# A change to a kernel

A Trainium2 kernel in raw Bass. Each change is traced through the code before it is run; then its result is given, and at the end why.

## The inputs

From the reference program:

~~~python
D_MODEL = 1024
BATCH = 1
SEQ = 256
DEPTH = 2
D_MIX = D_MODEL
GROUP_W = D_MIX // 4
ROPE_THETA = 500000.0
NORM_EPS = 1e-6
Q_BLOCK = 128
NEG = -1e30
FORCE = 1e4
F32 = jnp.float32
MLA_HEADS = 4
MLA_NOPE = 64
MLA_ROPE = 32
MLA_V = GROUP_W // MLA_HEADS
MLA_Q_RANK = 192
MLA_KV_RANK = 128
NSA_HEADS = 4
NSA_HD = GROUP_W // NSA_HEADS
NSA_ROT = NSA_HD // 4
CMP_STRIDE = 16
CMP_LEN = 2 * CMP_STRIDE
SEL_LEN = 64
SEL_TOPN = 16
WINDOW = 512
LRU_W = GROUP_W
LRU_BLOCKS = 4
LRU_BW = LRU_W // LRU_BLOCKS
LRU_C = 8.0
CONV_W = 4
SSD_HEADS = 4
SSD_HD = GROUP_W // SSD_HEADS
SSD_GROUPS = 2
SSD_STATE = 128
SSD_CHUNK = 128
SSD_DI = SSD_HEADS * SSD_HD
SSD_XBC = SSD_DI + 2 * SSD_GROUPS * SSD_STATE
MLA_COLS = MLA_Q_RANK + MLA_KV_RANK + MLA_ROPE
NSA_COLS = NSA_HEADS * NSA_HD + 6 * NSA_HD + 3 * NSA_HEADS
LRU_COLS = 2 * LRU_W
SSD_COLS = SSD_DI + SSD_XBC + SSD_HEADS
IN_COLS = MLA_COLS + NSA_COLS + LRU_COLS + SSD_COLS
D_FF = 3584
N_EXPERTS = 8
TOP_K = 2
~~~

The reference program's inputs, by name, type and shape:

~~~text
x: float32 [1, 256, 1024]
positions: int32 [256]
norm_mix: float32 [2, 1024]
w_in: float32 [2, 1024, 2544]
mla_q_norm: float32 [2, 192]
mla_w_uq: float32 [2, 192, 384]
mla_kv_norm: float32 [2, 128]
mla_w_ukv: float32 [2, 128, 512]
nsa_cmp_pe: float32 [2, 2, 32, 64]
nsa_w_cmp: float32 [2, 2, 2048, 64]
lru_conv_w: float32 [2, 4, 256]
lru_conv_b: float32 [2, 256]
lru_w_gate: float32 [2, 2, 4, 64, 64]
lru_b_gate: float32 [2, 2, 256]
lru_lambda: float32 [2, 256]
ssd_conv_w: float32 [2, 4, 768]
ssd_conv_b: float32 [2, 768]
ssd_dt_bias: float32 [2, 4]
ssd_a_log: float32 [2, 4]
ssd_d: float32 [2, 4]
group_norm: float32 [2, 4, 256]
w_out: float32 [2, 1024, 1024]
norm_ffn: float32 [2, 1024]
ffn_w_gate: float32 [1, 1024, 3584]
ffn_w_up: float32 [1, 1024, 3584]
ffn_w_down: float32 [1, 3584, 1024]
moe_router: float32 [1, 1024, 8]
moe_w_gate: float32 [1, 8, 1024, 3584]
moe_w_up: float32 [1, 8, 1024, 3584]
moe_w_down: float32 [1, 8, 3584, 1024]
norm_final: float32 [1024]
~~~

## The kernel

This version passes the check below. Parts that the changes do not touch are left out, as marked.

~~~python
from contextlib import ExitStack
import numpy as np
import concourse.bass as bass
from concourse import mybir
F32 = mybir.dt.float32
F32R = mybir.dt.float32r
I32 = mybir.dt.int32
U32 = mybir.dt.uint32
ALU = mybir.AluOpType
ACT = mybir.ActivationFunctionType
AX = mybir.AxisListType
P = 128
# ... lines 13 to 16 left out
QK = NOPE + ROPE
HD, NROT, NH = 64, 16, 4
# ... lines 19 to 27 left out
def trunk(nc, x, positions, norm_mix, w_in, mla_q_norm, mla_w_uq, mla_kv_norm, mla_w_ukv, nsa_cmp_pe,
# ... lines 29 to 31 left out
    D = x.shape[2]
    S = x.shape[1]
    L = norm_mix.shape[0]
    TB = S // P
    KT = D // P
# ... lines 37 to 39 left out
    NE = moe_w_gate.shape[1]
    NC = S // CSTRIDE - 1
    O_NSA = QR + KVR + ROPE
# ... lines 43 to 59 left out
    with ctx:
        def sb(name, shape, dt=F32):
            return ctx.enter_context(nc.sbuf_tensor(name, shape, dt))
        def sem(name):
            return ctx.enter_context(nc.semaphore(name))
        ring = sb("ring", [P, RING, SLOT])
        ident = sb("ident", [P, P])
        upper = sb("upper", [P, P])
        strict = sb("strict", [P, P])
        ones = sb("ones", [P, P])
# ... lines 70 to 74 left out
        iota = sb("iota", [P, P])
        minus_half = sb("minus_half", [P, 4])
        prow = sb("prow", [P, L, P])
        par = sb("par", [P, L, P])
# ... lines 79 to 98 left out
        xres = sb("xres", [P, TB, D])
        hn = sb("hn", [P, TB, D])
        hT = sb("hT", [P, KT, S])
        stat = sb("stat", [P, 44])
        rstd = sb("rstd", [P, 44])
        flag = sb("flag", [P, 1])
# ... lines 105 to 203 left out
        xT_hi = parts("xT_hi", KT, P)
        xT_lo = parts("xT_lo", KT, P)
        xg = take(KT, P)
# ... lines 207 to 210 left out
        pick = take(TB, P)
        tokv = take(TB, 3)
        slotv = take(3)
        slot_w = take(1)
        own_row = take(1)
        spare_row = take(1)
        spare_part = take(1)
        tok_at = take(TB)
        pickT = take(TB, P)
        last_pick = parts("last_pick", TB, P)
        last_w = take(1)
        logit = take(TB, NE)
        top = take(TB, 8)
        topf = take(TB, 8)
        topw = take(4, TB)
        hot = take(2, TB, NE)
# ... lines 227 to 237 left out
        topi = sb("topi", [P, TB, 8], U32)
        steer = sb("steer", [1, 4], I32)
        row_from = sb("row_from", [P, 1], U32)
        row_to = sb("row_to", [P, 1], U32)
        normed_rows = nc.dram_tensor("normed_rows", [S, D], F32, kind="Internal").ap()
        sum_rows = nc.dram_tensor("sum_rows", [S + P, D], F32, kind="Internal").ap()
        banks = [ctx.enter_context(nc.psum_tensor(f"bank{i}", [P, 512], F32)) for i in range(8)]
# ... lines 245 to 254 left out
        ms_ready, rstd_ready = sem("ms_ready"), sem("rstd_ready")
        hn_ready, proj_done = sem("hn_ready"), sem("proj_done")
# ... lines 257 to 273 left out
        route_logits, route_diff, route_exp = sem("route_logits"), sem("route_diff"), sem("route_exp")
# ... lines 275 to 277 left out
        to_ready, hn_stored, sums_stored = sem("to_ready"), sem("hn_stored"), sem("sums_stored")
        xg_in, y_added = sem("xg_in"), sem("y_added")
        sums_in = [sem(f"sums_in{tb}") for tb in range(TB)]
        xg_done, xg_ready = sem("xg_done"), sem("xg_ready")
        xT_hi_ready, xT_lo_ready = sem("xT_hi_ready"), sem("xT_lo_ready")
        y_ready, tok_at_ready, pickT_ready = sem("y_ready"), sem("tok_at_ready"), sem("pickT_ready")
        comb_done, comb_took = sem("comb_done"), sem("comb_took")
        half_added, raw_turned = sem("half_added"), sem("raw_turned")
# ... lines 286 to 291 stand in the diff
        for name, rows in (("mix", 8), ("ffn", 8), ("grp", 8), ("lcw", 8), ("lcb", 2), ("lbg", 4), ("lam", 2),
                           ("scw", 24), ("scb", 6), ("kvn", 1), ("qn", 2)):
            PR[name] = n
            n += rows
# ... lines 296 to 298 left out
        def pcol(l, name, i=0, rows=P):
            return par[0:rows, l, PR[name] + i:PR[name] + i + 1]
# ... lines 301 to 330 left out
        def _(pe):
# ... lines 332 to 363 left out
            give(pe.transpose(b_mix[:, 0:KT], prow[0:KT, 0, :], ident[0:KT, 0:KT]), 0)
            pe.wait_ge(x_in, 16 * TB)
            mark["raw", 0] = gave[0]
# ... lines 367 to 373 left out
            for l in range(L):
                pe.transpose(b_par[:, l * P:(l + 1) * P], prow[:, l, :], ident[:, :])
            for l in range(L):
                for c in range(2):
                    at = 2 * P + (2 * l + c) * (CLEN // 2)
                    mm = pe.transpose(b_par[:, at:at + CLEN // 2], pe_row[:, l, c, :], ident[0:CLEN // 2, 0:CLEN // 2])
            mm.then_inc(par_turned, 1)
            def products3(o, x_hi, x_lo, w, start, stop, low):
                if low:
# ... lines 383 to 385 left out
            def parts_of(u0, base, at, low):
                if low:
                    pe.wait_ge(lo_ready, u0 + (at + 1))
                else:
                    pe.wait_ge(hi_ready, u0 + (at + 1))
# ... lines 391 to 398 stand in the diff
                            for k in range(4):
# ... lines 400 to 405 stand in the diff
                    mm.then_inc(units_used, 1)
                def down(c, h):
                    if h == 0:
                        pe.wait_ge(hidT_lo_ready, s0 + n * (c + 1))
                    last = c == NCH - 1 and h == 1
                    order = [(i, low, (half,)) for i in range(n) for half in range(2) for low in (False, True)] if last \
                        else [(i, low, (0, 1)) for low in (False, True) for i in range(n)]
                    for i, low, halves in order:
                        w = parts_of(u0, base, at_down(c, h), low).rearrange("p (f n) -> p f n", f=2)
                        v = (c * n + i) % 2
                        for half in halves:
                            for f in range(2):
                                t = slice((2 * h + f) * P, (2 * h + f + 1) * P)
                                mm = products3(banks[4 + 2 * i + half][:, :], hidT_hi[:, v, t],
                                               hidT_lo[:, v, t], w[:, f, half * 512:(half + 1) * 512],
                                               c == 0 and h == 0 and f == 0, last and f == 1, low)
                        if n == TB and last and low and (i, halves) != (n - 1, (1,)):
                            mm.then_inc(proj_done, 1)
                        if n == 1 and last and low and halves == (0,):
                            mm.then_inc(half_made, 1)
                    mm.then_inc(units_used, 1)
                def turn_hid(c):
                    for i in range(n):
                        v = (c * n + i) % 2
                        pe.wait_ge(hid_ready, s0 + (c * n + i + 1))
                        for f in range(FT):
                            mm = pe.transpose(banks[2 + v][:, f * P:(f + 1) * P], hid[:, v, f * P:(f + 1) * P],
                                              ident[:, :])
# ... lines 434 to 458 left out
            for l in range(L):
# ... lines 460 to 464 left out
                def by_token(p, n, first):
                    b = [bank(1), bank(1)]
                    for h in range(2):
                        for low in (False, True):
                            w = parts_of(p, p, h, low).rearrange("p (k n) -> p k n", k=4)
                            for tb in range(TB):
                                t = slice(tb * P, (tb + 1) * P)
                                for k in range(4):
                                    if first and tb == 0 and k % 2 == 0 and not low:
                                        pe.wait_ge(dve_took, mark["raw", 2 * l] + 2 * h + k // 2 + 1)
# ... lines 475 to 544 left out
                for hp in range(2):
                    b = bank(1)
                    for i in range(2):
                        c0 = O_NSA + (2 * hp + i) * HD
# ... lines 549 to 785 left out
                if l == 0:
                    assert mark["raw", 1] % 4 == 0
                    ffn(TB, BASE_FFN[0], hT_hi, hT_lo, BASE_FFN[0], 0)
            for tb in range(TB):
                for h in range(2):
                    pe.wait_ge(half_added, 8 + 2 * tb + h + 1)
                    for i in range(4):
                        d = 4 * h + i
                        mm = pe.transpose(banks[2 * tb + h][:, i * P:(i + 1) * P], xres[:, tb, d * P:(d + 1) * P],
                                          ident[:, :])
                    mm.then_inc(raw_turned, 1)
            def fill_time(times):
                for _ in range(times):
                    pe.matmul(banks[5][:, 0:2 * P], ident[:, :], cbias[:, :], start=True, stop=True)
            pe.wait_ge(router_ready, 1)
            for tb, took in ((0, raw_act), (1, raw_dve)):
                pe.wait_ge(took, 2)
                for k in range(KT):
# ... lines 804 to 810 stand in the diff
            pe.matmul(banks[1][:, NE:2 * NE], strict[:, :], sel[:, 1, :], start=False, stop=True)\
                .then_inc(ranks_done, 1)
# ... lines 813 to 826 stand in the diff
                for tb in range(TB):
                    mm = pe.matmul(banks[6][:, 0:3], pick[:, tb, :], tokv[:, tb, :], start=(tb == 0),
                                   stop=(tb == TB - 1))
                mm.then_inc(slotv_done, 1)
            def turn_tokens(jobs_before):
# ... lines 832 to 834 left out
                for d in range(KT):
                    mm = pe.transpose(banks[6 + d // 4][:, (d % 4) * P:(d % 4 + 1) * P],
                                      xg_tok[:, d * P:(d + 1) * P], ident[:, :])
                mm.then_inc(xg_done, 1)
            def gather(jobs_before):
                pe.wait_ge(slotv_took, jobs_before + 1)
                pe.wait_ge(from_ready, jobs_before + 1)
                for d in range(KT):
                    for tb in range(TB):
                        mm = pe.matmul(banks[6 + d // 4][:, (d % 4) * P:(d % 4 + 1) * P],
                                       hn[:, tb, d * P:(d + 1) * P], pick[:, tb, :], start=(tb == 0),
                                       stop=(tb == TB - 1))
                mm.then_inc(xg_done, 1)
            def combine(tb, b0):
                for half in range(2):
                    mm = pe.matmul(banks[b0 + half][:, :], pickT[:, tb, :], ysb[:, half * 512:(half + 1) * 512],
                                   start=True, stop=True)
                mm.then_inc(comb_done, 1)
            def job(j, u0, s0, spilled=None):
                first = isinstance(j, int) and j == 0
                def more(c):
# ... lines 856 to 865 left out
                    if c == 3:
                        if spilled is not None:
                            pe.wait_ge(comb_took, spilled * 2 + 2)
                        pe.wait_ge(xg_ready, j + 1)
# ... lines 870 to 888 left out
            for tb in range(TB):
                for half in range(2):
                    for y, ready in ((xT_hi, last_hi), (xT_lo, last_lo)):
                        pe.wait_ge(ready, half + 1)
# ... lines 893 to 897 left out
        def _(sp):
# ... lines 899 to 954 left out
            for tb in range(TB):
                sp.dma_start(xres[:, tb, :], x[0, tb * P:(tb + 1) * P, :]).then_inc(x_in, 16)
# ... lines 957 to 975 left out
            sp.dma_start(out[0, 0:P, :], hn[:, 0, :]).then_inc(out_stored, 16)
            for half in range(2):
                cols = slice(half * 512, (half + 1) * 512)
                sp.wait_ge(out_ready[1], half + 1)
                sp.dma_start(out[0, P:2 * P, cols], hn[:, 1, cols]).then_inc(out_stored, 16)
            sp.wait_ge(out_stored, 16 * 3)
        @block.gpsimd
        def _(pool):
            chain = [0]
            def link(ins):
                chain[0] += 1
                ins.then_inc(pool_chain, 1)
                pool.wait_ge(pool_chain, chain[0])
# ... lines 989 to 1002 left out
            for i in range(16):
                pool.memset(inv[:, i:i + 1], float(inv_freq[i])).then_inc(inv_ready, 1)
# ... lines 1005 to 1030 left out
            def roots(n, i=0, last=True):
                c0 = 4 * sets[0] + i
# ... lines 1033 to 1036 left out
                pool.tensor_tensor(rstd[:, c0:c0 + n], stat[:, c0:c0 + n], minus_half[:, 0:n], ALU.pow)\
                    .then_inc(rstd_ready, 1)
            for l in range(L):
# ... lines 1040 to 1064 left out
                roots(2, 2)
                roots(2)
                if l == 0:
                    pool.wait_ge(*filled_by[0][mark["cmp", 0] - 1])
# ... lines 1069 to 1076 stand in the diff
            def gather(jobs_before):
                pool.wait_ge(from_ready, jobs_before + 1)
                pool.indirect_dma_start(xg_tok, None, normed_rows,
                                        bass.IndirectOffsetOnAxis(ap=row_from[:, 0:1], axis=0)).then_inc(xg_in, 16)
            def add_rows(jobs_before):
                pool.wait_ge(to_ready, jobs_before + 1)
                pool.wait_ge(y_ready, jobs_before * 2 + 2)
                pool.indirect_dma_start(sum_rows, bass.IndirectOffsetOnAxis(ap=row_to[:, 0:1], axis=0), ysb[:, :],
# ... lines 1085 to 1092 left out
            for tb in range(TB):
                pool.dma_start(xres[:, tb, :], sum_rows[tb * P:(tb + 1) * P, :]).then_inc(sums_in[tb], 16)
            for tb in range(TB):
                pool.wait_ge(last_sums, tb + 1)
                pool.tensor_tensor(rstd[:, 40 + tb:41 + tb], rstd[:, 42 + tb:43 + tb], minus_half[:, 0:1], ALU.pow)\
                    .then_inc(rstd_ready, 1)
        @block.scalar
        def _(act):
            chain = [0]
            took = [0]
            def link(ins):
                chain[0] += 1
                ins.then_inc(act_chain, 1)
                act.wait_ge(act_chain, chain[0])
# ... lines 1107 to 1122 left out
            def split(p, dmas=1, n=512):
# ... lines 1124 to 1128 left out
                act.activation(dst[:, :, 0:n], slot_k(p)[:, :, 0:n], ACT.Copy).then_inc(hi_ready, 1)
            def split_turned(norm, groups=range(4)):
                l, which = divmod(norm, 2)
                c0 = PR["ffn" if which else "mix"]
                for g in groups:
                    n = mark["raw", norm] + g
                    act.wait_ge(*filled_by[0][n])
                    for k in range(2):
                        hi = act.activation(hT_hi[:, 2 * g + k, :], banks[n % 4][:, k * S:(k + 1) * S], ACT.Copy,
                                            scale=par[:, l, c0 + 2 * g + k:c0 + 2 * g + k + 1])
                    hi.then_inc(hT_hi_ready, 1)
            def ffn(n, base, u0, s0, fill0, filled0, ahead, more=None):
                landed = [0] * RING
                def split(at):
# ... lines 1143 to 1148 left out
                    act.activation(w_hi[:, (base + at) % SPLIT, :], ring[:, i, :], ACT.Copy).then_inc(hi_ready, 1)
                def turned(c):
                    for i in range(n):
                        v = (c * n + i) % 2
                        act.wait_ge(hidT_done, s0 + (c * n + i + 1))
                        act.activation(hidT_hi[:, v, :], banks[2 + v][:, :], ACT.Copy).then_inc(hidT_hi_ready, 1)
                for c in range(NCH):
# ... lines 1156 to 1164 left out
                    if c == 0 and n == TB:
                        act.wait_ge(rstd_ready, 8)
# ... lines 1167 to 1179 left out
            for l in range(L):
# ... lines 1181 to 1206 left out
                act.wait_ge(rstd_ready, 8 * l + 2)
                for unit, n in ((0, UA), (1, UB + SSD_H)):
                    split(p + 3 + 2 * unit, 1 if unit else 2, 512 if unit else UB + SSD_H)
                    split(p + 4 + 2 * unit)
                    for tb in range(TB):
                        b = filled()
                        act.activation(utok[:, tb, unit * UA:unit * UA + n], b[:, 0:n], ACT.Copy,
                                       scale=rstd[:, 20 * l + tb:20 * l + tb + 1])\
                            .then_inc(act_took, 1)
                b = filled()
                act.activation(rrow[:, :], b[:, 0:S], ACT.Copy).then_inc(act_took, 1)
# ... lines 1218 to 1232 left out
                for i in range(4):
                    b = filled()
                    act.activation(xraw[:, i, 3:3 + S], b[:, 0:S], ACT.Copy).then_inc(act_took, 1)
                for tb in range(TB):
                    b = filled()
                    act.activation(qtok[:, tb, :, :], b[:, 0:MLA_H * QK].rearrange("p (h d) -> p h d", h=MLA_H),
                                   ACT.Copy).then_inc(act_took, 1)
                    v = filled()[:, :].rearrange("p (h d) -> p h d", h=MLA_H)
                    act.activation(kcat[:, tb, :, 0:NOPE], v[:, :, 0:NOPE], ACT.Copy)
                    act.activation(vtok[:, tb, :, 0:HD], v[:, :, NOPE:], ACT.Copy).then_inc(act_took, 1)
                for hp in range(2):
                    b = filled()
                    act.activation(nqT[0:HD, 2 * hp:2 * hp + 2, :],
                                   b[0:HD, :].rearrange("p (h t) -> p h t", h=2), ACT.Copy).then_inc(act_took, 1)
# ... lines 1247 to 1278 left out
                for n in range(len(AJ) + 1):
# ... lines 1280 to 1314 left out
                    if n == 6:
                        act.wait_ge(rstd_ready, 8 * l + 4)
                        for tb in range(TB):
                            r0 = 4 * (5 * l + 2) + tb
                            e = act.activation(yn[:, 0, tb, :], oa[:, tb, :], ACT.Copy, scale=rstd[:, r0:r0 + 1])
# ... lines 1320 to 1323 left out
                    if n == 7:
                        act.wait_ge(dve_took, mark["yT", l, 0])
                        act.activation(yT_hi[:, 0:2, :], yT[:, 0:2, :], ACT.Copy).then_inc(yT_hi_ready, 1)
                    if n == 8:
                        act.wait_ge(dve_took, mark["yT", l, 2])
                        act.activation(yT_hi[:, 2:4, :], yT[:, 2:4, :], ACT.Copy).then_inc(yT_hi_ready, 1)
                        split(p + 11)
                        act.wait_ge(lru_vec, 4 * l + 4)
                        act.activation(lt1[:, :, :], lgate[:, :, :], ACT.Square, scale=GW ** -0.5).then_inc(lru_act, 1)
# ... lines 1333 to 1338 left out
                act.activation(yT_hi[:, 4:6, :], yT[:, 4:6, :], ACT.Copy).then_inc(yT_hi_ready, 1)
                split(p + 12)
                split(p + 13)
                act.wait_ge(dve_took, mark["yT", l, 1])
                act.activation(yT_hi[:, 6:8, :], yT[:, 6:8, :], ACT.Copy).then_inc(yT_hi_ready, 1)
                filled0 = list(fills)
                split(p + 14)
# ... lines 1346 to 1362 stand in the diff
                    split(p + 16)
                    ffn(TB, BASE_FFN[0], BASE_FFN[0], 0, 0, filled0, 3)
                    fills[:] = [n + 16 * FFN_SLOTS // RING for n in filled0]
            act.wait_ge(route_diff, 1)
            act.activation(topw[:, 1, :], topw[:, 0, :], ACT.Exp).then_inc(route_exp, 1)
            PER_JOB = 16 * FFN_SLOTS // RING
            def weighted_output(u0, jobs_before):
                act.wait_ge(units_used, u0)
                act.wait_ge(to_ready, jobs_before + 1)
                for half in range(2):
                    act.activation(ysb[:, half * 512:(half + 1) * 512], banks[4 + half][:, :], ACT.Copy,
                                   scale=slot_w[:, 0:1]).then_inc(y_ready, 1)
            def plain_output(u0):
                act.wait_ge(units_used, u0)
                for half in range(2):
                    act.activation(ysb[:, half * 512:(half + 1) * 512], banks[4 + half][:, :], ACT.Copy)\
                        .then_inc(y_ready, 1)
            def split_tokens(jobs_before, u_read=None):
                act.wait_ge(xg_ready, jobs_before + 1)
# ... lines 1382 to 1391 stand in the diff
                def more():
                    if spilled is None:
                        weighted_output(u0, j)
                    else:
                        plain_output(u0)
                ffn(1, BASE_FFN[1], u0, s0, j * PER_JOB, fills, ahead, more)
# ... lines 1398 to 1411 left out
            for half in range(2):
                if half == 1:
                    act.wait_ge(units_used, novf_r * FFN_SLOTS + (BASE_FFN[1] + NE * FFN_SLOTS))
                act.activation(xT_hi[:, 4 * half:4 * half + 4, :],
                               banks[4 + half][:, :].rearrange("p (k t) -> p k t", k=4), ACT.Copy,
                               scale=last_w[:, 0:1]).then_inc(last_hi, 1)
# ... lines 1418 to 1422 left out
        def _(dve):
            chain = [0]
            took = [0]
            def link(ins):
                chain[0] += 1
                ins.then_inc(dve_chain, 1)
                dve.wait_ge(dve_chain, chain[0])
# ... lines 1430 to 1439 left out
            def signal(ins, name, s):
                counts[name] = counts.get(name, 0) + 1
                ins.then_inc(s, 1)
                dve.wait_ge(s, counts[name])
# ... lines 1444 to 1488 left out
            def split_turned(norm, groups=range(4)):
                l, which = divmod(norm, 2)
                c0 = PR["ffn" if which else "mix"]
# ... lines 1492 to 1526 left out
            def ffn(n, base, u0, s0, ahead, more=None):
                def split(at):
# ... lines 1529 to 1532 left out
                    dve.tensor_tensor(w_lo[:, v, :], ring[:, (base + at) % RING, :], w_hi[:, v, :].bitcast(F32),
                                      ALU.subtract).then_inc(lo_ready, 1)
                def turned(c):
                    for i in range(n):
                        v = (c * n + i) % 2
                        dve.wait_ge(hidT_hi_ready, s0 + (c * n + i + 1))
                        dve.tensor_tensor(hidT_lo[:, v, :], banks[2 + v][:, :], hidT_hi[:, v, :].bitcast(F32),
                                          ALU.subtract).then_inc(hidT_lo_ready, 1)
                def hidden(c):
                    dve.wait_ge(units_used, u0 + (at_up(c, 1) + 1))
                    dve.wait_ge(silu_done, s0 + n * (c + 1))
                    if c == 0 and n == TB:
                        dve.wait_ge(rstd_ready, 8)
# ... lines 1546 to 1574 left out
            for l in range(L):
# ... lines 1576 to 1580 left out
                if l == 0:
# ... lines 1582 to 1589 left out
                    dve.tensor_copy(pe_t[:, :, :, :], b[:, 2 * P:2 * P + L * CLEN]
                                              .rearrange("p (l c j) -> p l c j", l=L, c=2)).then_inc(par_taken, 1)
# ... lines 1592 to 1599 left out
                dve.wait_ge(rstd_ready, 8 * l + 2)
# ... lines 1601 to 1604 left out
                if l > 0:
                    dve.wait_ge(late_in, 16 * 2)
                    link(dve.memset(router[:, KT * NE:RW + (KT - 1) * NE], 0.0))
                    gain = par[:, 1, PR["ffn"]:PR["ffn"] + KT].unsqueeze(2).broadcast_to([P, KT, NE])
# ... lines 1609 to 1636 left out
                dve.wait_ge(rstd_ready, 8 * l + 3)
# ... lines 1638 to 1656 left out
                gain = par[0:96, l, PR["qn"]:PR["qn"] + 2].unsqueeze(2).broadcast_to([96, 2, S])
# ... lines 1658 to 1666 left out
                def conv(dst, raw, w, bias_, n, lo, hi):
                    made = {}
                    for t in range(4):
                        for i in range(lo, hi):
# ... lines 1671 to 1673 left out
                            else:
                                after(made[i])
                                ins = dve.scalar_tensor_tensor(out=dst[:, i, :], in0=raw[:, i, t:t + S],
# ... lines 1677 to 1703 left out
                for half in range(2):
# ... lines 1705 to 1709 left out
                    ins = dve.tensor_tensor(cin[r, :, :, :], src, pos, ALU.add)
# ... lines 1711 to 1713 left out
                def score_rows(n):
# ... lines 1715 to 1719 left out
                    scale = float(QK if br == "mla" else HD) ** -0.5
# ... lines 1721 to 1743 left out
                def outputs(n):
# ... lines 1745 to 1759 left out
                    if br in ("win", "cmp"):
                        ins = dve.tensor_tensor(ob[:, tb, :], ob[:, tb, :], ot[:, :], ALU.add)
# ... lines 1762 to 1765 left out
                def turned_output(grp):
                    b = filled()
                    at = 2 * W_OUT_ORDER.index(grp)
                    gain = par[:, l, PR["grp"] + 2 * grp:PR["grp"] + 2 * grp + 2].unsqueeze(2)\
# ... lines 1770 to 1778 left out
                for n in range(len(AJ) + 2):
# ... lines 1780 to 1784 left out
                    if n == 4:
# ... lines 1786 to 1790 left out
                        for hp in range(2):
                            b = filled()
                            for i in range(2):
# ... lines 1794 to 1797 left out
                                ins = dve.scalar_tensor_tensor(out=dec1[:, h, :], in0=b[:, i * S + P:(i + 1) * S],
# ... lines 1799 to 1845 left out
                    if n == 5:
                        dve.wait_ge(ssd_act, 3 * l + 3)
                        for d, w in ((dec0, S), (dec1, P)):
                            b = filled()
                            for g_ in range(SSD_G):
                                v = d[:, 2 * g_:2 * g_ + 2, :]
                                sc = b[:, g_ * w:(g_ + 1) * w].unsqueeze(1).broadcast_to([P, 2, w])
                                ins = dve.tensor_tensor(v, v, sc, ALU.mult)
# ... lines 1854 to 1876 left out
                    if n == 7:
                        turned_output(0)
                        dve.wait_ge(rstd_ready, 8 * l + 5)
# ... lines 1880 to 1901 left out
                    if n == 9:
                        dve.wait_ge(lru_act, 5 * l + 5)
                        link(dve.reciprocal(lrstd[:, :], lrstd[:, :]))
                        for i in range(2):
                            ins = dve.scalar_tensor_tensor(out=yT[:, 4 + i, :], in0=lgate[:, i, :],
# ... lines 1907 to 1910 left out
                dve.wait_ge(rstd_ready, 8 * l + 6)
                r0 = 4 * (5 * l + 3)
                for tb in range(TB):
                    ins = dve.tensor_scalar(yn[:, 1, tb, :], ob[:, tb, :], rstd[:, r0 + tb:r0 + tb + 1], None, ALU.mult)
                tell(ins, "yn", yn_ready)
                split(p + 12)
                turned_output(1)
# ... lines 1918 to 1933 stand in the diff
                    split(p + 15)
                    split(p + 16)
                    ffn(TB, BASE_FFN[0], BASE_FFN[0], 0, 3)
                    split(BASE_MIX[1])
                    add_sums(1, BASE_FFN[0] + FFN_SLOTS - 1)
            def rows_to(jobs_before):
                dve.wait_ge(y_added, jobs_before * 16)
                dve.wait_ge(slotv_took, jobs_before)
                dve.tensor_copy(slot_w[:, :], slotv[:, 1:2])
                dve.scalar_tensor_tensor(out=spare_part[:, :], in0=slotv[:, 2:3], scalar=-1.0, in1=spare_row[:, :],
                                         op0=ALU.add, op1=ALU.mult).then_inc(to_part, 1)
                dve.wait_ge(to_part, jobs_before)
                dve.tensor_tensor(row_to[:, :], slotv[:, 0:1], spare_part[:, :], ALU.subtract).then_inc(to_ready, 1)
            for h in range(2):
                dve.wait_ge(raw_turned, 2 + h + 1)
                dve.tensor_copy(hT[:, 4 * h:4 * h + 4, P:2 * P],
                                banks[2 + h][:, :].rearrange("p (k t) -> p k t", k=4)).then_inc(raw_dve, 1)
# ... lines 1951 to 1971 stand in the diff
                                          in1=sel[:, :, :], op0=ALU.add, op1=ALU.mult))
            link(dve.tensor_scalar(rank[:, :, 0:NE], rank1[:, :, :], -1.0, None, ALU.add))
            for tb in range(TB):
                ins = dve.tensor_scalar(pick[:, tb, :], iota[:, :], rank[:, tb, 0:1], None, ALU.is_equal)
                if tb == 0:
                    link(ins)
                else:
# ... lines 1979 to 1984 stand in the diff
                link(dve.reciprocal(topw[:, 2, :], topw[:, 2, :]))
                link(dve.tensor_tensor(topw[:, 3, :], topw[:, 1, :], topw[:, 2, :], ALU.mult))
                for tb in range(TB):
                    link(dve.tensor_scalar(gatew[:, tb, :], hot[:, 0, tb, :], topw[:, 2, tb:tb + 1], None, ALU.mult))
                    link(dve.scalar_tensor_tensor(out=gatew[:, tb, :], in0=hot[:, 1, tb, :],
                                                  scalar=topw[:, 3, tb:tb + 1], in1=gatew[:, tb, :], op0=ALU.mult,
                                                  op1=ALU.add))
                link(dve.tensor_copy(jgate[:, :, 0:NE], gatew[:, :, :]))
                for tb in range(TB):
                    ins = dve.tensor_scalar(tokv[:, tb, 1:2], ones[:, 0:1], jgate[:, tb, 0:1], None, ALU.mult)
                ins.then_inc(pick_ready, 1)
            def picks(j):
                for tb in range(TB):
                    dve.tensor_scalar(pick[:, tb, :], iota[:, :], rank[:, tb, bass.ds(j, 1)], None, ALU.is_equal)
                    ins = dve.tensor_scalar(tokv[:, tb, 1:2], ones[:, 0:1], jgate[:, tb, bass.ds(j, 1)], None, ALU.mult)
                ins.then_inc(pick_ready, 1)
            def rows_from(jobs_before):
                dve.wait_ge(slotv_done, jobs_before + 1)
                dve.tensor_copy(slotv[:, :], banks[6][:, 0:3]).then_inc(slotv_took, 1)
                dve.tensor_copy(row_from[:, :], banks[6][:, 0:1]).then_inc(from_ready, 1)
            def gathered(jobs_before):
                dve.wait_ge(xg_done, jobs_before)
                for i in range(2):
                    gain = par[:, 1, PR["ffn"] + 4 * i:PR["ffn"] + 4 * i + 4].unsqueeze(2).broadcast_to([P, 4, P])
                    ins = dve.tensor_tensor(xg[:, 4 * i:4 * i + 4, :],
                                            banks[6 + i][:, :].rearrange("p (d t) -> p d t", d=4), gain, ALU.mult)
                ins.then_inc(xg_ready, 1)
            def split_tokens(jobs_before):
                dve.wait_ge(xT_hi_ready, jobs_before + 1)
                dve.tensor_tensor(xT_lo[:, :, :], xg[:, :, :], xT_hi[:, :, :].bitcast(F32), ALU.subtract)\
                    .then_inc(xT_lo_ready, 1)
            def crowded():
                link(dve.tensor_scalar(ovf[:, :], cnt[:, :], float(P), None, ALU.is_gt))
                link(dve.tensor_tensor_scan(ovpos[:, :], ones[:, 0:NE], ovf[:, :], 0.0, ALU.mult, ALU.add))
            def spill(o):
                link(dve.scalar_tensor_tensor(out=in_job[:, :], in0=ovpos[:, :], scalar=float(o + 1), in1=ovf[:, :],
                                              op0=ALU.is_equal, op1=ALU.mult))
                pickj = in_job[:, :].unsqueeze(1).broadcast_to([P, TB, NE])
# ... lines 2023 to 2025 left out
                link(dve.tensor_scalar(rank[:, :, NE + o:NE + o + 1], rank[:, :, NE + o:NE + o + 1], -1.0 - P, None,
                                       ALU.add))
                link(dve.tensor_tensor(prod8[:, 0, :], in_job[:, :], iota[:, 0:NE], ALU.mult))
                link(dve.tensor_reduce(steer_f[:, o:o + 1], prod8[:, 0, :], AX.X, ALU.add))
# ... lines 2030 to 2051 stand in the diff
            def turned_picks(jobs_before, spilled):
                dve.wait_ge(slotv_took, jobs_before)
                for tb in range(TB):
                    ins = dve.tensor_scalar(tok_at[:, tb:tb + 1], slotv[:, 0:1], float(-tb * P), None, ALU.add)
                ins.then_inc(tok_at_ready, 1)
                dve.wait_ge(tok_at_ready, spilled)
                for tb in range(TB):
                    dve.tensor_scalar(pickT[:, tb, :], iota[:, :], tok_at[:, tb:tb + 1], slotv[:, 1:2],
                                      ALU.is_equal, ALU.mult)
                    dve.tensor_scalar(last_pick[:, tb, :], iota[:, :], tok_at[:, tb:tb + 1], None, ALU.is_equal)
                dve.tensor_copy(last_w[:, :], slotv[:, 1:2]).then_inc(pickT_ready, 1)
            def add_combined(tb, b0, blocks_before):
                dve.wait_ge(comb_done, blocks_before + 1)
                for half in range(2):
                    r = xres[:, tb, half * 512:(half + 1) * 512]
                    ins = dve.tensor_tensor(r, r, banks[b0 + half][:, :], ALU.add)
                ins.then_inc(comb_took, 1)
            def job(j, u0, s0, spilled=None):
                first = isinstance(j, int) and j == 0
                def more(c):
                    if first and c == 0:
                        gates_of_tokens()
                    if first and c == 1:
                        rows_from(0)
                        crowded()
                    if first and c in (3, 4, 6):
# ... lines 2078 to 2107 left out
            for half in range(2):
                part = slice(4 * half, 4 * half + 4)
                dve.wait_ge(last_hi, half + 1)
                dve.scalar_tensor_tensor(out=xT_lo[:, part, :],
                                         in0=banks[4 + half][:, :].rearrange("p (k t) -> p k t", k=4),
                                         scalar=last_w[:, 0:1], in1=xT_hi[:, part, :].bitcast(F32), op0=ALU.mult,
                                         op1=ALU.subtract).then_inc(last_lo, 1)
# ... lines 2115 to 2120 left out
            def sum_halves(tb):
                at = 40 + 2 * tb
                dve.wait_ge(ms_ready, 14 * L + 2 * tb + 2)
# ... lines 2124 to 2131 left out
            dve.wait_ge(rstd_ready, 8 * L + 1)
# ... lines 2133 to 2135 left out
            dve.wait_ge(rstd_ready, 8 * L + 2)
# ... lines 2137 to 2155 left out
~~~

## The check

Each version is built for the chip and then run in the instruction-level simulator with its race detector on. The run must end, and the outputs must be finite and agree with the reference within bounds. A version can fail by a data race, a semaphore race, a deadlock, NaN or inf, wrong values, a read of memory that it has not written, or a refusal by the build. The simulator fills memory that was never written with NaN and refuses most reads of bytes that still belong to an earlier tile.

## Change 1, to the kernel above

~~~diff
--- before.py
+++ after.py
@@ -286,6 +286,7 @@
         raw_act, raw_dve, router_ready = sem("raw_act"), sem("raw_dve"), sem("router_ready")
         pick0_ready, xg0_done, xg0_took = sem("pick0_ready"), sem("xg0_done"), sem("xg0_took")
         x0_hi, x0_lo = sem("x0_hi"), sem("x0_lo")
+        hn1_ready = sem("hn1_ready")
         out_ready, out_stored = [sem(f"out_ready{tb}") for tb in range(TB)], sem("out_stored")
         last_hi, last_lo, last_done, last_added = sem("last_hi"), sem("last_lo"), sem("last_done"), sem("last_added")
         PR, n = {}, 0
@@ -391,8 +392,6 @@
                 return (w_lo if low else w_hi)[:, (base + at) % SPLIT, :]
             def ffn(n, base, x_hi, x_lo, u0, s0, more=None, first=False):
                 def project(bank0, c, h, at):
-                    if first and bank0 == 0 and c == 0:
-                        pe.wait_ge(x0_lo, h + 1)
                     for low in (False, True):
                         w = parts_of(u0, base, at, low).rearrange("p (k n) -> p k n", k=4)
                         for i in range(n):
@@ -400,6 +399,8 @@
                                 t = slice(i * P, (i + 1) * P)
                                 if n == TB and bank0 == 0 and c == 0 and i == 0 and k % 2 == 0 and not low:
                                     pe.wait_ge(dve_took, mark["raw", 1] + 2 * h + k // 2 + 1)
+                                if first and bank0 == 0 and c == 0 and k % 2 == 0 and not low:
+                                    pe.wait_ge(x0_lo, 2 * h + k // 2 + 1)
                                 mm = products3(banks[bank0 + (c * n + i) % 2][:, :], x_hi[:, 4 * h + k, t],
                                                x_lo[:, 4 * h + k, t], w[:, k, :], h == 0 and k == 0,
                                                h == 1 and k == 3, low)
@@ -804,7 +805,7 @@
                     mm = pe.matmul(banks[2 * tb][:, 0:RW], hT[:, k, tb * P:(tb + 1) * P],
                                    router[:, k * NE:k * NE + RW], start=(k == 0), stop=(k == KT - 1))
                 mm.then_inc(route_logits, 1)
-            fill_time(3)
+            fill_time(2)
             pe.wait_ge(sel_ready, 1)
             pe.matmul(banks[1][:, 0:NE], strict[:, :], sel[:, 0, :], start=True, stop=True)
             pe.matmul(banks[1][:, NE:2 * NE], ones[:, :], sel[:, 0, :], start=True, stop=False)
@@ -813,14 +814,15 @@
             pe.matmul(banks[3][:, 0:NE], ones[:, :], sel[:, 0, :], start=True, stop=False)
             pe.matmul(banks[3][:, 0:NE], ones[:, :], sel[:, 1, :], start=False, stop=True)\
                 .then_inc(ranks_done, 1)
-            fill_time(1)
+            fill_time(2)
             pe.wait_ge(pick0_ready, 1)
-            pe.wait_ge(hn_ready, TB)
+            pe.wait_ge(hn_ready, 1)
+            pe.wait_ge(hn1_ready, 1)
             for d in range(KT):
                 for tb in range(TB):
-                    mm = pe.matmul(banks[6 + d // 4][:, (d % 4) * P:(d % 4 + 1) * P], hn[:, tb, d * P:(d + 1) * P],
+                    mm = pe.matmul(banks[4 + d // 2][:, (d % 2) * P:(d % 2 + 1) * P], hn[:, tb, d * P:(d + 1) * P],
                                    pick[:, tb, :], start=(tb == 0), stop=(tb == TB - 1))
-                if d % 4 == 3:
+                if d % 2 == 1:
                     mm.then_inc(xg0_done, 1)
             def slot_values(jobs_before):
                 pe.wait_ge(pick_ready, jobs_before + 1)
@@ -1069,8 +1071,8 @@
                     mixer_weights(1)
                 roots(1, 0, False)
                 roots(1, 1)
-            for tb in range(TB):
-                pool.wait_ge(hn_ready, tb + 1)
+            for tb, ready in ((0, hn_ready), (1, hn1_ready)):
+                pool.wait_ge(ready, 1)
                 pool.dma_start(normed_rows[tb * P:(tb + 1) * P, :], hn[:, tb, :]).then_inc(hn_stored, 16)
             for r0, tb in ((0, 0), (P, 1), (S, 0)):
                 pool.dma_start(sum_rows[r0:r0 + P, :], xres[:, tb, :]).then_inc(sums_stored, 16)
@@ -1346,17 +1348,20 @@
                 if l == 0:
                     split(p + 15)
                     split_turned(1)
+                if l == 1:
+                    for h in range(2):
+                        act.wait_ge(raw_turned, h + 1)
+                        act.activation(hT[:, 4 * h:4 * h + 4, 0:P],
+                                       banks[h][:, :].rearrange("p (k t) -> p k t", k=4), ACT.Copy)\
+                            .then_inc(raw_act, 1)
                 for tb in range(TB):
                     act.wait_ge(half_added, 8 * l + 2 * tb + 2)
                     mean_square(5 * l + 4, tb, xres[:, tb, :], D, hn[:, tb, :])
-                    if l == 1 and tb == 0:
-                        for h in range(2):
-                            act.wait_ge(raw_turned, h + 1)
-                            act.activation(hT[:, 4 * h:4 * h + 4, 0:P],
-                                           banks[h][:, :].rearrange("p (k t) -> p k t", k=4), ACT.Copy)\
-                                .then_inc(raw_act, 1)
                 if l == 1:
                     split(p + 15)
+                    act.wait_ge(rstd_ready, 8 * l + 8)
+                    act.activation(hn[:, 1, :], xres[:, 1, :], ACT.Copy,
+                                   scale=rstd[:, 20 * l + 17:20 * l + 18]).then_inc(hn1_ready, 1)
                     split(p + 16)
                     fills[:] = filled0
                 if l == 0:
@@ -1382,10 +1387,10 @@
                 if u_read is not None:
                     act.wait_ge(units_used, u_read)
                 act.activation(xT_hi[:, :, :], xg[:, :, :], ACT.Copy).then_inc(xT_hi_ready, 1)
-            for h in range(2):
-                act.wait_ge(xg0_took, h + 1)
-                act.activation(xT_hi[:, 4 * h:4 * h + 4, :], xg[:, 4 * h:4 * h + 4, :], ACT.Copy).then_inc(x0_hi, 1)
-            act.wait_ge(x0_hi, 2)
+            for q in range(4):
+                act.wait_ge(xg0_took, q + 1)
+                act.activation(xT_hi[:, 2 * q:2 * q + 2, :], xg[:, 2 * q:2 * q + 2, :], ACT.Copy).then_inc(x0_hi, 1)
+            act.wait_ge(x0_hi, 4)
             act.activation(flag2[:, :], ones[:, 0:1], ACT.Copy).then_inc(xT_hi_ready, 1)
             def job(j, u0, s0, spilled=None):
                 ahead = 3 if isinstance(j, int) and j == 0 else 0
@@ -1918,16 +1923,6 @@
                 split_output(3)
                 split(p + 13)
                 split(p + 14)
-                if l == 1:
-                    link(dve.memset(slotv[:, :], 0.0))
-                    link(dve.tensor_tensor_reduce(pick[:, 0, :], ident[:, :], iota[:, :], 1.0, 0.0, ALU.mult, ALU.add,
-                                                  own_row[:, 0:1]))
-                    link(dve.tensor_scalar(spare_row[:, :], own_row[:, :], float(S), None, ALU.add))
-                    for tb in range(TB):
-                        link(dve.tensor_scalar(tokv[:, tb, 0:1], own_row[:, :], float(tb * P), None, ALU.add))
-                    link(dve.memset(tokv[:, :, 2:3], 1.0))
-                    link(dve.tensor_copy(slot_w[:, :], slotv[:, 1:2]))
-                    dve.tensor_copy(row_to[:, :], spare_row[:, :]).then_inc(to_ready, 1)
                 add_sums(2 * l, p + 13)
                 if l == 0:
                     split_turned(1)
@@ -1951,21 +1946,23 @@
             link(dve.memset(rank[:, :, NE:JT], -1.0))
             link(dve.memset(jgate[:, :, NE:JT], 0.0))
             c0 = 4 * (5 * (L - 1) + 4)
+            each = iota[:, 0:NE].unsqueeze(1).broadcast_to([P, 2, NE])
             for tb in range(TB):
-                r = rstd[:, c0 + tb:c0 + tb + 1]
-                dve.wait_ge(rstd_ready, 8 * (L - 1) + 6 + tb + 1)
-                signal(dve.tensor_scalar(hn[:, tb, :], xres[:, tb, :], r, None, ALU.mult), "hn", hn_ready)
                 dve.wait_ge(route_logits, tb + 1)
-                link(dve.tensor_scalar(logit[:, tb, :], banks[2 * tb][:, 0:NE], r, None, ALU.mult))
-                link(dve.max(out=top[:, tb, :], in_=logit[:, tb, :]))
-                link(dve.max_index(out=topi[:, tb, :], in_max=top[:, tb, :], in_values=logit[:, tb, :]))
-            link(dve.tensor_copy(topf[:, :, :], topi[:, :, :]))
-            for i in range(2):
-                for tb in range(TB):
-                    link(dve.tensor_scalar(hot[:, i, tb, :], iota[:, 0:NE], topf[:, tb, i:i + 1], None,
-                                           ALU.is_equal))
+                raw = banks[2 * tb][:, 0:NE]
+                link(dve.max(out=top[:, tb, :], in_=raw))
+                link(dve.max_index(out=topi[:, tb, :], in_max=top[:, tb, :], in_values=raw))
+                link(dve.tensor_copy(topf[:, tb, 0:2], topi[:, tb, 0:2]))
+                link(dve.tensor_tensor(hot[:, :, tb, :], each,
+                                       topf[:, tb, 0:2].unsqueeze(2).broadcast_to([P, 2, NE]), ALU.is_equal))
+                if tb == 0:
+                    dve.wait_ge(rstd_ready, 8 * (L - 1) + 7)
+                    signal(dve.tensor_scalar(hn[:, 0, :], xres[:, 0, :], rstd[:, c0:c0 + 1], None, ALU.mult), "hn",
+                           hn_ready)
             signal(dve.tensor_tensor(sel[:, :, :], hot[:, 0, :, :], hot[:, 1, :, :], ALU.add), "sel", sel_ready)
-            signal(dve.tensor_tensor(topw[:, 0, :], top[:, :, 1], top[:, :, 0], ALU.subtract), "diff", route_diff)
+            link(dve.tensor_tensor(topw[:, 0, :], top[:, :, 1], top[:, :, 0], ALU.subtract))
+            dve.wait_ge(rstd_ready, 8 * (L - 1) + 8)
+            signal(dve.tensor_tensor(topw[:, 0, :], topw[:, 0, :], rstd[:, c0:c0 + TB], ALU.mult), "diff", route_diff)
             dve.wait_ge(ranks_done, 1)
             link(dve.scalar_tensor_tensor(out=rank1[:, :, :],
                                           in0=banks[1][:, 0:TB * NE].rearrange("p (t e) -> p t e", t=TB), scalar=1.0,
@@ -1979,6 +1976,15 @@
                     signal(ins, "pick0", pick0_ready)
             dve.wait_ge(ranks_done, 2)
             link(dve.tensor_copy(cnt[:, :], banks[3][:, 0:NE]))
+            link(dve.memset(slotv[:, :], 0.0))
+            link(dve.tensor_tensor_reduce(pickT[:, 0, :], ident[:, :], iota[:, :], 1.0, 0.0, ALU.mult, ALU.add,
+                                          own_row[:, 0:1]))
+            link(dve.tensor_scalar(spare_row[:, :], own_row[:, :], float(S), None, ALU.add))
+            for tb in range(TB):
+                link(dve.tensor_scalar(tokv[:, tb, 0:1], own_row[:, :], float(tb * P), None, ALU.add))
+            link(dve.memset(tokv[:, :, 2:3], 1.0))
+            link(dve.tensor_copy(slot_w[:, :], slotv[:, 1:2]))
+            dve.tensor_copy(row_to[:, :], spare_row[:, :]).then_inc(to_ready, 1)
             def gates_of_tokens():
                 dve.wait_ge(route_exp, 1)
                 link(dve.tensor_scalar(topw[:, 2, :], topw[:, 1, :], 1.0, None, ALU.add))
@@ -2030,22 +2036,25 @@
             def steered():
                 link(dve.tensor_reduce(steer_f[:, 3:4], ovf[:, :], AX.X, ALU.add))
                 signal(dve.tensor_copy(steer[0:1, :], steer_f[0:1, :]), "steer", steer_ready)
-            def gathered0(h):
-                dve.wait_ge(xg0_done, h + 1)
-                gain = par[:, 1, PR["ffn"] + 4 * h:PR["ffn"] + 4 * h + 4].unsqueeze(2).broadcast_to([P, 4, P])
-                signal(dve.tensor_tensor(xg[:, 4 * h:4 * h + 4, :],
-                                         banks[6 + h][:, :].rearrange("p (d t) -> p d t", d=4), gain, ALU.mult),
+            def gathered0(q):
+                dve.wait_ge(xg0_done, q + 1)
+                at = PR["ffn"] + 2 * q
+                gain = par[:, 1, at:at + 2].unsqueeze(2).broadcast_to([P, 2, P])
+                signal(dve.tensor_tensor(xg[:, 2 * q:2 * q + 2, :],
+                                         banks[4 + q][:, 0:2 * P].rearrange("p (d t) -> p d t", d=2), gain, ALU.mult),
                        "xg0", xg0_took)
-            def split0(h):
-                dve.wait_ge(x0_hi, h + 1)
-                dve.tensor_tensor(xT_lo[:, 4 * h:4 * h + 4, :], xg[:, 4 * h:4 * h + 4, :],
-                                  xT_hi[:, 4 * h:4 * h + 4, :].bitcast(F32), ALU.subtract).then_inc(x0_lo, 1)
+            def split0(q):
+                dve.wait_ge(x0_hi, q + 1)
+                dve.tensor_tensor(xT_lo[:, 2 * q:2 * q + 2, :], xg[:, 2 * q:2 * q + 2, :],
+                                  xT_hi[:, 2 * q:2 * q + 2, :].bitcast(F32), ALU.subtract).then_inc(x0_lo, 1)
             gathered0(0)
-            split0(0)
-            gathered0(1)
-            dve.tensor_copy(flag[:, 0:1], ones[:, 0:1]).then_inc(xg_ready, 1)
-            split0(1)
-            dve.wait_ge(x0_lo, 2)
+            for q in range(4):
+                if q < 3:
+                    gathered0(q + 1)
+                if q == 2:
+                    dve.tensor_copy(flag[:, 0:1], ones[:, 0:1]).then_inc(xg_ready, 1)
+                split0(q)
+            dve.wait_ge(x0_lo, 4)
             dve.tensor_copy(flag[:, 0:1], ones[:, 0:1]).then_inc(xT_lo_ready, 1)
             split(BASE_FFN[1] + 1)
             split(BASE_FFN[1] + 2)
~~~

### Trace

Step 1. Hunks in order.
- New semaphore `hn1_ready`.
- `project`: the `x0_lo` wait moves inside the k loop, with values per pair of k.
- `fill_time(3)` becomes 2 and the later `fill_time(1)` becomes 2; both write bank 5.
- PE first gather: banks 6 and 7 become banks 4 to 7, columns 0:256, with four `xg0_done` increments; it waits `hn_ready` 1 and `hn1_ready` 1.
- Pool: the stores of `hn` wait one semaphore per block.
- ACT: the raw `hT` copies move ahead of the mean squares; a new ACT write of `hn[:, 1, :]`; `xT_hi` split in four.
- DVE: the setup of `slotv`, `own_row`, `tokv`, `slot_w`, `row_to` moves after `cnt`, with `pickT` as scratch; routing reads raw PSUM logits and rstd enters later; `gathered0` and `split0` run by quarters.

Step 2. Does each `hn_ready` wait still have its increments? "hn" is now signalled once, so the count ends at 1. The printed waits are PE `pe.wait_ge(hn_ready, 1)` and the Pool tuple's `(0, hn_ready)`, value 1. `hn1_ready` is raised once by ACT and waited at 1 by PE and Pool. One increment per wait leaves no alternative that could meet it.

Step 3. ACT write of `hn[:, 1, :]`. Which rstd column? DVE used `c0 + tb` with c0 = 4*(5+4) = 36, so 37; ACT uses 20*1+17 = 37. Its wait is 8+8 = 16, and the old DVE wait for tb 1 was 8+6+1+1 = 16. `mean_square` also writes `hn[:, 1, :]` as its elementwise output. ACT queue order alone would not be completion, but the rstd value comes through `ms_ready` and the Pool `pow`, so the wait at 16 lies behind the mean square's completion. `xres[:, 1, :]` is final at `half_added` 12, which ACT waits just before. The scale is a [P,1] SBUF operand, legal on ScalarE. The last `xres` overwrite by Pool DMA follows Pool's own `hn1_ready` wait. DVE's `hn[:, 0, :]` waits 8+7 = 15, the old value for tb 0.

Step 4. Can the early raw copies hang? ACT waits `raw_turned` 1 and 2; PE raises these after `half_added` 9 and 10, which come from DVE `add_sums`. PE waits no layer-1 FFN mean square in front of those transposes. ACT reads banks 0 and 1; PE writes the logits into bank 0 only after `raw_act` 2. The `hT` columns 0:128 they overwrite had DVE and ACT readers earlier, and those are behind `raw_turned`. ACT then waits `half_added` 10 and 12, already on their way.

Does the wait on rstd 16 close a cycle? Pool needs only the two mean squares issued before it. `split(p + 16)` now comes after this wait, but DVE's way to `add_sums` and the roots does not pass through that unit in the printed lines. Lines 1444 to 1488 are left out. No cycle is visible.

Step 5. Raw routing. tb 0: DVE waits `route_logits` 1, `max` reads bank 0, columns 0:8, while PE writes bank 2 for tb 1: separate banks. tb 1: wait 2, read of bank 2. `max_index` has SBUF `in_max` and PSUM `in_values`; the PSUM page exempts the inputs of the MATCH_VALUE_LOAD + FIND_INDEX_8 pair from its two-PSUM-input limit, and here only one is in PSUM anyway. Eight values suffice for the top eight. rstd is positive, so the order is unchanged; only near ties by rounding could move.

Shapes: `each` is [P,2,8], `hot[:, :, tb, :]` is [P,2,8], and `topf[:, tb, 0:2]` broadcasts to [P,2,8]. Only columns 0:2 of `topf` are written and only those are read. The exponent input is (top1 - top0)*rstd with [P,TB] on both sides; it equals the former difference of scaled logits. The wait at 16 precedes it. Each routing result that a later DVE instruction of this chain reads has a `link` or `signal`; the VectorE page says that the DRAIN does not make a read after write safe.

Step 6. After routing, PE writes bank 1 behind `sel_ready`; DVE has finished banks 0 and 2 then. Bank 3's raw copy finished before `raw_dve` 2. Unchanged in kind.

Step 7. Is bank 4 or 5 free for the gather? The mixer sums from those banks were added before `half_added` 12, which PE waited in the transposes. `fill_time` writes bank 5 on PE itself and nobody reads it; the gather's `start` overwrites. In bank 4: d=0 tb 0 starts, tb 1 adds; d=1 starts, which clears the bank's bits but not d=0's finished data; tb 1 then adds at its own columns. `xg0_done` 1 comes at d=1, when PE leaves the bank for bank 5. The middle quarter q=2 has d=4,5 in bank 6; the last has d=6,7 in bank 7, count 4. DVE reads 4+q at count q+1, so no two engines share a bank.

Step 8. Who next writes banks 4 to 7? `down(0, 0)` writes 4 and 5 after `hidT_lo_ready`, a DVE product issued after all `gathered0` calls, each of which waits for its own completion. `slot_values` writes bank 6 after `pick_ready` 1, from `gates_of_tokens`, also later on DVE. A `fill_time` call in the left-out lines of job 0 would meet DVE on bank 5; none is printed.

Step 9. Quarter handoff. DVE: gather 0; gather 1, split 0; gather 2, split 1; gather 3, flag, split 2; split 3. ACT produces `x0_hi` q+1 from `xg0_took` q+1. `split0(0)` needs only took 1, already given: no loop. Totals are 4 for `xg0_took`, `x0_hi`, `x0_lo`, and the final waits say 4. The `xg_ready` flag follows gather 3's completion.

PE waits: h=0 k=0 is 1, k=2 is 2; h=1 k=0 is 3, k=2 is 4. x index 4h+k, 4h+k+1 is exactly quarter 2h+k//2. The high pass of `project` at bank0 0 waits before any low pass; the bank0 2 pass of the same half relied on the same gate order before. The gain columns `PR["ffn"] + 2q` match d = 2q, 2q+1.

Step 10. The moved setup. `pick` now holds live data for PE's gather, so would the scratch write clash? It goes to `pickT[:, 0, :]`, a different `take`, next written in `turned_picks` and not read before that. `slotv` is rewritten by `rows_from(0)`, later on DVE. `tokv` column 0 is read by `slot_values` behind `pick_ready`. `slot_w` and `row_to` are read after `to_ready` 1, raised once here as before; ACT's `weighted_output` and Pool's `add_rows` wait on it. DVE needs nothing from them before this point, so the delay cannot lock.

Step 11. Weighing. No printed line yields a fault. The riskiest new access is the ACT write of `hn[:, 1, :]` over the mean square's output, closed by `act.wait_ge(rstd_ready, 8 * l + 8)` and `pe.wait_ge(hn1_ready, 1)`; next is the gather into banks 4 and 5, closed by `half_added` 12. The remainder lies in unseen lines (another `hn_ready` waiter, a fill on bank 5). The forecast is that the version will pass.

Verdict before the run: it passes the check (chance of passing: 83 in 100).

### Result

The version passed the check. It also gave the right result on a Trainium2 chip.

## Why change 1 passed

A near version failed with a data race:

~~~text
PsumBankConflict: PSUM bank conflict (core 0): DVE READ(bank6) and the earlier PE WRITE(bank6) both use PSUM bank 6, partitions 0-31, and nothing orders them: the earlier instruction is PE instruction #2628 and engine DVE is only synchronized with PE instructions through #2624.
Prior Instruction I-3218 :  PE Matmult out=[dt.float32@bank6_set+384:[[512, 128], [1, 128]]] in=[dt.float32@work_set+23200:[[24832, 128], [1, 128]], dt.float32@hn_set+1408:[[2048, 128], [1, 128]]] start_tensor_calc=False stop_tensor_calc=True tile_size=(128, 128) tile_position=(0, 0)  update:S[xg0_done]++1
[cut]
~~~

From that version to this one:

~~~diff
--- before.py
+++ after.py
@@ -821,5 +821,5 @@
             for d in range(KT):
                 for tb in range(TB):
-                    mm = pe.matmul(banks[6 + d // 4][:, (d % 4) * P:(d % 4 + 1) * P], hn[:, tb, d * P:(d + 1) * P],
+                    mm = pe.matmul(banks[4 + d // 2][:, (d % 2) * P:(d % 2 + 1) * P], hn[:, tb, d * P:(d + 1) * P],
                                    pick[:, tb, :], start=(tb == 0), stop=(tb == TB - 1))
                 if d % 2 == 1:
@@ -2042,6 +2042,6 @@
                 gain = par[:, 1, at:at + 2].unsqueeze(2).broadcast_to([P, 2, P])
                 signal(dve.tensor_tensor(xg[:, 2 * q:2 * q + 2, :],
-                                         banks[6 + q // 2][:, (q % 2) * 2 * P:(q % 2 + 1) * 2 * P]
-                                         .rearrange("p (d t) -> p d t", d=2), gain, ALU.mult), "xg0", xg0_took)
+                                         banks[4 + q][:, 0:2 * P].rearrange("p (d t) -> p d t", d=2), gain, ALU.mult),
+                       "xg0", xg0_took)
             def split0(q):
                 dve.wait_ge(x0_hi, q + 1)
@@ -2052,6 +2052,7 @@
                 if q < 3:
                     gathered0(q + 1)
+                if q == 2:
+                    dve.tensor_copy(flag[:, 0:1], ones[:, 0:1]).then_inc(xg_ready, 1)
                 split0(q)
-            dve.tensor_copy(flag[:, 0:1], ones[:, 0:1]).then_inc(xg_ready, 1)
             dve.wait_ge(x0_lo, 4)
             dve.tensor_copy(flag[:, 0:1], ones[:, 0:1]).then_inc(xT_lo_ready, 1)
~~~

The easiest place to break is the handoff of the first gather from PE to DVE. The change raises `xg0_done` after every second d, so `gathered0(0)` may read while PE is still working on d=2 and d=3. Banks must therefore split at the same places as the increments. `banks[4 + d // 2]` does that: `xg0_done` q+1 arrives when d=2q and d=2q+1 are complete and PE moves on to the next bank, while DVE reads `banks[4 + q][:, 0:2 * P]`.

The near version kept `banks[6 + d // 4]` with an increment at `d % 2 == 1`. Its message names a PE write at bank6+384 with `stop_tensor_calc=True` and `xg0_done`: that is d=3, tb=1, instruction #2628. DVE was synchronized only through #2624, four matmuls earlier, which is d=1, tb=1, so the read is likely that of `gathered0(0)`. The columns differ (0:256 against 384:512), but the bank is the same.

The deciding rule is in the message and in the Trainium skill's PSUM page: two engines must be ordered by bank and 32-partition quadrant, not by address. The kernel before the change raised `xg0_done` only at `d % 4 == 3`, when the bank was finished.

The trace in hindsight. The forecast was right. Step 7 decided it: it paired each `xg0_done` count with one bank, 4+q, and concluded that "no two engines share a bank", exactly what the near version violates. Recounted: increments at d=1, 3, 5, 7 give 4; `half_added` ends at 12; the rstd waits are 15 and 16. Steps 4, 7 and 8 rested partly on left-out lines: the DVE code behind `add_sums`, the earlier users of banks 4 and 5, and possible fills in job 0. Step 3 took from unseen code how `ms_ready` leads to the `pow`. The pass settles these doubts for the simulator's checks; the chip run shows a right result only.

To carry over. When a producer's semaphore is raised more often so that a reader of PSUM can start earlier, check that PE has left the whole bank at each increment, not merely the columns that the reader takes.
